# A change to a kernel

A Trainium2 kernel in raw Bass. Each change is traced through the code before it is run; then its result is given, and at the end why.

## The inputs

From the reference program:

~~~python
D_MODEL = 1024
BATCH = 1
SEQ = 256
DEPTH = 2
N_MIXERS = 4
EPS = 1e-6
Q_BLOCK = 128
CHUNK = 128
MLA_HEADS = 8
MLA_NOPE = 128
MLA_ROPE = 64
MLA_V = 128
MLA_Q_LORA = 384
MLA_KV_LORA = 256
ROPE_THETA = 10000.0
DIFF_HEADS = 8
DIFF_HD = D_MODEL // (2 * DIFF_HEADS)
MLSTM_HEADS = 8
MLSTM_QK = D_MODEL // 2 // MLSTM_HEADS
MLSTM_V = D_MODEL // MLSTM_HEADS
RET_HEADS = D_MODEL // 256
RET_QK = 256
RET_V = 2 * D_MODEL // RET_HEADS
FFN_HIDDEN = 2816
CONV_W = 3
DEPTH_2 = 1
HEAD_DIM = 64
MOBA_HEADS = 8
MOBA_BLOCK = 256
MOBA_TOPK = 3
DSA_HEADS = 8
DSA_MAX_TOPK = 256
IDX_HEADS = 8
IDX_DIM = 64
N_GROUPS = 4
EXPERTS_PER_GROUP = 8
N_EXPERTS = N_GROUPS * EXPERTS_PER_GROUP
EXPERT_TOPK = 2
EXPERT_FF = 512
DISPATCH_BLOCK = 256
Q_CHUNK = 128
RMS_EPS = 1e-6
NEG = -1e30
MOBA_WIDTH = MOBA_HEADS * HEAD_DIM
DSA_WIDTH = DSA_HEADS * HEAD_DIM
IDX_SCALE = (IDX_HEADS * IDX_DIM) ** -0.5
IN_COLS = sum(IN_SIZES)
SPLIT_POINTS = tuple(int(v) for v in np.cumsum(IN_SIZES)[:-1])
def setup_inputs(seed=0):
    out = dict(first_inputs(seed))
    for name, value in second_inputs(seed + 1).items():
        if name != "x":
            out[name + "_2"] = value
    return out
def setup_inputs(seed=0):
    import zlib
    import numpy as np
    out = dict(_drawn_inputs(seed))
    spreads = {}
    factors = {'ffn_conv_b': 3.262,
     'diff_subln_g': 3.859,
     'g_mix_2': 4.96,
     'g_ffn_2': 4.033,
     'b_group_2': 8.0,
     'b_expert_2': 8.0,
     'g_final_2': 2.836}
    for name, (base, spread) in spreads.items():
        noise = np.random.default_rng([zlib.crc32(name.encode()), seed]).standard_normal(out[name].shape)
        drawn = base * np.exp(spread * noise) if base else spread * noise
        out[name] = __import__('jax').numpy.asarray(drawn.astype(out[name].dtype))
    for name, factor in factors.items():
        out[name] = (out[name] * factor).astype(out[name].dtype)
    return out
~~~

## The kernel

This version passes the check below. Parts that the changes do not touch are left out, as marked.

~~~python
from contextlib import ExitStack
import numpy as np
import concourse.bass as bass
from concourse import mybir
F32 = mybir.dt.float32
F32R = mybir.dt.float32r
I32 = mybir.dt.int32
ALU = mybir.AluOpType
ACT = mybir.ActivationFunctionType
AX = mybir.AxisListType.X
P = 128
S = 256
NT = S // P
D = 1024
KT = D // P
EPS = 1e-6
# ... lines 17 to 66 left out
QKV = ["q0", "k0", "q1", "k1", "q2", "v0", "k2", "v1", "q3", "v2", "k3", "v3"]
# ... lines 68 to 154 left out
def build(nc, A, cst, out):
    G, A_, BANK, TURNS, W = plan()
    ctx = ExitStack()
    with ctx:
# ... lines 159 to 182 left out
        st = sb("st", [P, 64])
# ... lines 184 to 186 left out
        def view(at, n):
            return room[:, at:at + n]
# ... lines 189 to 253 left out
        h_ready, h_squares = sem("h_ready"), sem("h_squares")
        eps_set, sums_ready, guessed = sem("eps_set"), sem("sums_ready"), sem("guessed")
# ... lines 256 to 310 left out
        def _(sp):
            def load(p, moves, turn=0):
                if p >= RING:
                    sp.wait_ge(low_ready, p - RING + 1 + TURN * turn)
                for dst, src in moves:
                    sp.dma_start(dst, src).then_inc(piece_here[p % RING], 16)
# ... lines 317 to 324 left out
            def rows_on(dst, src):
                sp.dma_start(dst, src.rearrange("(r m) -> r m", m=P)).then_inc(s_rows, 16)
            def pre_gains(n, src):
                if n:
                    sp.wait_ge(xn_ready, 4 * n)
                sp.dma_start(gpre[:, :], src.partition_broadcast(P)).then_inc(gpre_here, 16)
            def post_gains(n, src):
# ... lines 332 to 335 left out
                sp.dma_start(gpost[:, :], src.partition_broadcast(P)).then_inc(gpost_here, 16)
# ... lines 337 to 409 left out
            for name, at in [("qi", 3072), ("ki", 3584), ("qa", 0), ("ka", 512), ("va", 1024), ("qb", 1536),
                             ("kb", 2048), ("vb", 2560)]:
                if name == "ki":
                    weights(W[name], w_in[:, at:at + 72], [(0, 8, 0, 72)])
                else:
                    weights(W[name], w_in[:, at:at + 512], two)
# ... lines 416 to 418 left out
            for x, at in [("a", 3656), ("b", 4680)]:
                for n in range(2):
                    weights(W["g" + x] + 2 * n, w_in[:, at + 512 * n:at + 512 * n + 512], two)
# ... lines 422 to 479 left out
        def _(pe):
# ... lines 481 to 495 left out
            def transposes(g, blocks):
                b = begin(g)
                at = 0
                for n, src in enumerate(blocks):
                    rows, cols = src.shape[0], src.shape[1]
                    ins = pe.transpose(b[0:cols, at:at + rows], src, ident[0:rows, 0:rows])
                    if n == 0 and len(blocks) > 1:
                        behind(ins)
                    at += rows
# ... lines 505 to 522 left out
            def by_token(g0, p0, x, k_counts, widths, order=None, k_from=0, k_all=None):
# ... lines 524 to 527 left out
                for n, ks in enumerate(k_counts):
# ... lines 529 to 531 left out
                    for ct in sorted(cols, key=lambda ct: group[ct]):
                        c, t = ct
                        at = sum(widths[:c])
                        if k0 == 0:
                            begin(group[ct])
                        for k in range(ks):
                            k_tile(k0 + k)
                            first, ins = product(bank[BANK[group[ct]]][:, 0:widths[c]],
                                                 [y[:, k0 + k, t * P:t * P + P] for y in x],
                                                 [y[:, k, at:at + widths[c]] for y in w],
# ... lines 542 to 560 left out
            def attention(name, q_of, k_of, values, by_tokens, ready, beside=None):
                heads, maps = STAGES[name]
                sc, tr, ou = A_[name]
                for s in range(heads + 3):
# ... lines 565 to 590 left out
                    if s >= 3:
                        hd = s - 3
                        moved(pe, tr[hd])
                        if by_tokens:
                            b = bank[BANK[ou[hd]]] if hd % 2 else begin(ou[hd])
                            for t in range(NT):
                                at = S * (hd % 2) + t * P
                                for k in range(NT):
                                    ins = pe.matmul(b[:, at:at + P], pT[:, hd % 2, k, t * P:t * P + P],
                                                    values(hd, k), start=k == 0, stop=k == NT - 1)
                        else:
# ... lines 602 to 604 left out
                            at = 64 * (hd % 2) if m == 64 else 0
                            for k in range(NT):
                                ins = pe.matmul(b[at:at + m, 0:S], v[k], pT[:, hd % 2, k, :],
# ... lines 608 to 799 left out
            for hd in range(8):
                b = begin(G["index"] + hd)
                at = 64 * (hd % 2)
                for t in range(NT):
                    ins = pe.matmul(b[:, t * S:t * S + S], qiT[at:at + 64, hd // 2, t * P:t * P + P],
                                    kiT[at:at + 64, :], start=True, stop=True)
# ... lines 806 to 964 left out
        def _(act):
# ... lines 966 to 975 left out
            def squares(dst, src, junk, done, scale=1.0):
                act.activation(junk, src, ACT.Square, scale=scale, accum_out=dst).then_inc(done, 1)
            def h_sums(site, dst=16, junk=None):
# ... lines 979 to 985 left out
                guess(st[:, dst:dst + 2], st[:, 0:2], D)
            def guess(dst, sums, width):
                act.activation(dst, sums, ACT.Abs_reciprocal_sqrt, bias=eps_t[:, 0:1],
                               scale=1.0 / width).then_inc(guessed, 1)
# ... lines 990 to 993 left out
            def copy(g, dst, src, func=ACT.Copy, scale=1.0):
                full(act, g)
                act.activation(dst, src, func, scale=scale).then_inc(bank_moved[BANK[g]], 1)
            def high_part(g, dst, src, scale=1.0):
                full(act, g)
                act.activation(dst, src, ACT.Copy, scale=scale).then_inc(x_high, 1)
# ... lines 1000 to 1004 left out
            def tiles(g, dst, t, n, scale=1.0):
                copy(g, dst[:, 0:n, t * P:t * P + P], bank[BANK[g]][:, 0:n * P].rearrange("p (a b) -> p a b", b=P), scale=scale)
# ... lines 1007 to 1169 left out
            def head_out(g, hd, b):
                if hd % 2:
                    full(act, g)
                    for x in range(4):
                        at = 2 * (hd - 1) + x
                        squares(ss_o[:, at:at + 1], b[:, P * x:P * x + P], score[:, x // 2, P * (x % 2):P * (x % 2) + P],
# ... lines 1176 to 1193 left out
            split(W["qa"] + 3)
            for t in range(NT):
                g = G["ki_t"] + t
                copy(g, kiT[:, t * P:t * P + P], bank[BANK[g]][:, 0:P])
            split(W["qa"] + 4)
            for hd in range(8):
                if hd >= 2:
                    act.wait_ge(scored, hd - 1)
                g = G["index"] + hd
                full(act, g)
                act.activation(relu[:, hd % 2, :], bank[BANK[g]][:, :], ACT.Relu).then_inc(bank_moved[BANK[g]], 1)
            for name, behind, dst in [("qa", "ka", qaT), ("va", "va", va), ("ka", "va", kaT),
                                      ("qb", "kb", qbT)]:
                split(W[behind] + 3)
                for t in range(NT):
                    if name[0] == "v":
                        g = G[name] + t
                        copy(g, dst[:, t, :], bank[BANK[g]][:, :], scale=st[:, 28 + t:29 + t])
                    else:
                        tiles(G[name + "_t"] + t, dst, t, 4, HD_SCALE if name == "ka" else 1.0)
            def hyb_beside(s):
                split(min(W["vb"] + s + 3, W["pa"] + max(s // 2 - 2, 0) if s < 14 else W["pb"] + 3))
                if s == 0:
                    for t in range(NT):
                        tiles(G["kb_t"] + t, kbT, t, 4, HD_SCALE)
                elif s == 1:
                    for t in range(NT):
                        copy(G["vb"] + t, vb[:, t, :], bank[BANK[G["vb"] + t]][:, :], scale=st[:, 28 + t:29 + t])
                elif s in (3, 5, 7, 9):
                    n = s // 2 - 1
                    for t in range(NT):
                        g = G[("ga0", "ga1", "gb0", "gb1")[n]] + t
                        copy(g, (siga, sigb)[n // 2][:, t, 512 * (n % 2):512 * (n % 2) + 512], bank[BANK[g]][:, :],
                             ACT.Sigmoid, st[:, 28 + t:29 + t])
            def half_head(g, hd, b):
                at = 64 * (hd % 2)
                high_part(g, (hh, xh)[hd // 8][at:at + 64, hd % 8 // 2, :], b[at:at + 64, 0:S])
            attention("hyb_att", True, half_head, hyb_beside)
            split(W["pb"] + 3)
            high_tiles("mix_t", TILE_HALVES, 4)
            split(W["end"])
            h_sums(5)
            for t in range(NT):
                tiles(G["x5"] + t, xT, t, 4)
            load_table(ACT.Exp)
            for n in range(2):
                act.wait_ge(logits_max, n + 1)
                act.activation(r_exp[n], r_dif[n], ACT.Exp).then_inc(logits_exp, 1)
            def pair(n):
                act.wait_ge(h1_full, 1 + n)
                act.activation(silu, bank[0][:, :], ACT.Silu).then_inc(silu_ready, 1)
                act.wait_ge(hidT_full, 1 + n)
                act.activation(hidT.rearrange("p a b -> p (a b)"), bank[0][:, :], ACT.Copy).then_inc(hidT_ready, 1)
                for hf in range(2):
                    act.wait_ge(y_full, 2 * n + (1 + hf))
                    act.activation(yh[:, 512 * hf:512 * hf + 512], bank[1 + hf][:, :], ACT.Copy).then_inc(y_high, 1)
            act.wait_ge(flag_ready, 1)
            over = act.value_load(flag[0:1, 0:1], min_val=0, max_val=1)
            with act.Fori(0, NP) as i:
                pair(i)
            with act.If(over):
                with act.Fori(NP, ROUNDS * NP) as n:
                    pair(n)
                act.wait_ge(last_added, 4 * ROUNDS)
            load_table(ACT.Abs_reciprocal_sqrt)
            for n, (t, hf) in enumerate(HALVES):
                act.wait_ge(last_added, n + 1)
                squares(st[:, 2 + 2 * t + hf:3 + 2 * t + hf], h[:, t, 512 * hf:512 * hf + 512],
                        view(512 * n, 512), last_squares)
            act.wait_ge(last_sums, 1)
            guess(st[:, 16:18], st[:, 18:20], D)
            act.wait_ge(gained, 5)
            for hf in range(2):
                x = xn[:, 1, 512 * hf:512 * hf + 512]
                act.activation(x, x, ACT.Copy, scale=st[:, 17:18]).then_inc(out_ready[1], 1)
        @block.vector
        def _(dve):
            steps = [0]
            def link(ins):
                steps[0] += 1
# ... lines 1274 to 1286 stand in the diff
            def blocks(ap, n):
                return ap[:, 0:n * P].rearrange("p (a b) -> p a b", b=P)
            x_parts = [0]
            def low_part(g, low_, high_, src, scale=None):
                x_parts[0] += 1
                dve.wait_ge(x_high, x_parts[0])
                if scale is None:
                    ins = dve.tensor_tensor(low_, src, high_, ALU.subtract)
                else:
                    ins = dve.scalar_tensor_tensor(low_, src, scale, high_, ALU.mult, ALU.subtract)
                ins.then_inc(bank_moved[BANK[g]], 1)
            def low_tiles(name, order, n, first=0, scale=None):
                for i, (t, q) in enumerate(order):
                    g = G[name] + i
                    x = [y[:, first + n * q:first + n * q + n, t * P:t * P + P] for y in (xl, xh)]
                    low_part(g, x[0], x[1], blocks(bank[BANK[g]], n), scale)
            def normed(site, by_rows=False):
                dve.wait_ge(h_squares, 2 * site + 2)
                refined(st[:, 16:18], st[:, 0:2])
                dve.wait_ge(gpre_here, 16 * (site + 1))
                for t, q in HALVES:
                    x = slice(512 * q, 512 * q + 512)
                    if by_rows:
                        dst = blocks(xn[:, t, x], 4)
                        src, g = (y.rearrange("p (d k) -> p k d", k=KT)[:, 4 * q:4 * q + 4, :] for y in (h[:, t, :], gpre[:, :]))
                    else:
                        dst, src, g = xn[:, t, x], h[:, t, x], gpre[:, x]
                    dve.scalar_tensor_tensor(dst, src, st[:, 16 + t:17 + t], g, ALU.mult, ALU.mult).then_inc(xn_ready, 1)
            def x_transposed(name, site):
                normed(site)
                low_tiles(name, HALVES, 4)
            def x_gained(name, site):
                dve.wait_ge(gpre_here, 16 * (site + 1))
                for t, q in HALVES:
                    dve.wait_ge(*((h_ready, 2 * (site - 1) + t + 1) if site else (s_x, 32)))
                    x = slice(512 * q, 512 * q + 512)
                    dve.tensor_tensor(xn[:, t, x], h[:, t, x], gpre[:, x], ALU.mult).then_inc(xn_ready, 1)
                low_tiles(name, HALVES, 4)
                dve.wait_ge(h_squares, 2 * site + 2)
                refined(st[:, 28:30], st[:, 0:2])
                dve.tensor_copy(st[:, 30:32], st[:, 28:30]).then_inc(scales_ready, 1)
            def post(site, banks, ring_groups):
                dve.wait_ge(gpost_here, 16 * (site + 1))
                for n, b in enumerate(banks):
                    t, hf = divmod(n, 2)
                    dve.wait_ge(post_squares, 4 * site + n + 1)
                    ins = dve.tensor_tensor(xn[:, t, 512 * hf:512 * hf + 512], bank[b][:, :],
                                            gpost[:, 512 * hf:512 * hf + 512], ALU.mult)
                    ins.then_inc(bank_moved[b] if ring_groups else vec, 1)
                if not ring_groups:
                    steps[0] += 4
                sums = st[:, 2:6].rearrange("p (t h) -> p t h", h=2)
                dve.tensor_tensor(st[:, 18:20], sums[:, :, 0], sums[:, :, 1], ALU.add).then_inc(sums_ready, 1)
                dve.wait_ge(sums_ready, site + 1)
                refined(st[:, 16:18], st[:, 18:20])
                for g in ring_groups or []:
                    moved(dve, g)
                for t in range(NT):
                    dve.scalar_tensor_tensor(h[:, t, :], xn[:, t, :], st[:, 16 + t:17 + t], h[:, t, :],
                                             ALU.mult, ALU.add).then_inc(h_ready, 1)
            rotations = []
            def turned():
                if len(rotations) > 1:
                    moved(dve, rotations[-2])
                return rt[:, len(rotations) % 2]
            def rope(g, t, nh, dst, off=0):
                swapped = turned()
                rotations.append(g)
                x = bank[BANK[g]][:, off:off + nh * HD]
                src = x.rearrange("p (h two d) -> p h two d", two=2, d=32)
                t2 = swapped[:, 0:nh * HD].rearrange("p (h two d) -> p h two d", two=2, d=32)
                cb = cos[:, t, :].unsqueeze(1).to_broadcast([P, nh, HD])
                scale = st[:, 28 + t:29 + t]
                xr = x.rearrange("p (h d) -> p h d", d=HD)
                for y in range(2):
                    sb_ = sin[:, t, 32 * y:32 * y + 32].unsqueeze(1).to_broadcast([P, nh, 32])
                    ins = dve.scalar_tensor_tensor(t2[:, :, y, :], src[:, :, 1 - y, :], scale, sb_, ALU.mult, ALU.mult)
                link(ins)
                link(dve.scalar_tensor_tensor(xr, xr, scale, cb, ALU.mult, ALU.mult))
                a, b = x, swapped[:, 0:nh * HD]
                if nh == 1:
                    a, b = (y.unsqueeze(1).to_broadcast([P, 2, HD]) for y in (a, b))
                dve.tensor_tensor(dst, a, b, ALU.add).then_inc(bank_moved[BANK[g]], 1)
            exps_done = [0]
            def attention(name, bias=None, output=None, beside=None):
                heads, maps = STAGES[name]
                sc, tr, ou = A_[name]
                for s in range(heads + 4):
                    if s < heads:
                        c = s % 2
                        for j in range(maps):
                            g = sc[s, j]
                            full(dve, g)
                            src = bank[BANK[g]][:, :].rearrange("p (t k) -> p t k", t=NT)
                            if bias:
                                ap, factor = bias(s)
                                ins = dve.scalar_tensor_tensor(sc_sb[:, c, j], ap, factor, src, ALU.mult, ALU.subtract)
# ... lines 1384 to 1388 left out
                                src = sc_sb[:, c, j]
                            ins = dve.tensor_reduce(att[:, 1, c, j, :], src, AX, ALU.min)
# ... lines 1391 to 1393 left out
                    if 1 <= s <= heads:
# ... lines 1395 to 1401 left out
                        for t in range(NT):
                            p0, r0 = prob(hd, 0, maps, t), att[:, 3, c, 0, t:t + 1]
                            ins = dve.tensor_scalar(p0, p0, r0, None, ALU.mult, ALU.add, accum_out=att[:, 0, c, 0, t:t + 1])
                        if maps == 2:
# ... lines 1406 to 1410 left out
                            for t in range(NT):
                                p0 = prob(hd, 0, maps, t)
                                ins = dve.scalar_tensor_tensor(p0, bank[BANK[g]][:, t * S:t * S + S], att[:, 3, c, 1, t:t + 1],
                                                               p0, ALU.mult, ALU.add)
# ... lines 1415 to 1420 left out
            dve.memset(eps_t[:, 0:1], EPS).then_inc(eps_set, 1)
# ... lines 1422 to 1445 left out
            def rotated_queries(n):
# ... lines 1447 to 1450 left out
                src = bank[BANK[g]][:, 0:2 * P]
                c = cos.unsqueeze(2).to_broadcast([P, NT, 2, HD])
                for y in range(2):
                    s_ = sin[:, :, 32 * y:32 * y + 32].unsqueeze(2).to_broadcast([P, NT, 2, 32])
                    d, x = (z.rearrange("p (t h two d) -> p t h two d", t=NT, h=2, two=2) for z in (r1, src))
                    ins = dve.tensor_tensor(d[:, :, :, y, :], x[:, :, :, 1 - y, :], s_, ALU.mult)
                link(ins)
                x = src.rearrange("p (t h d) -> p t h d", t=NT, h=2)
                link(dve.tensor_tensor(x, x, c, ALU.mult))
                dve.tensor_tensor(mla_rr[:, :, P * n:P * n + P], r3(src, b=P), r3(r1, b=P),
                                  ALU.add).then_inc(bank_moved[BANK[g]], 1)
# ... lines 1462 to 1479 left out
            def tile(n, b, par):
                x, u = [fbuf[b][a] for a in range(2)], [bank[b][:, a * S:a * S + S] for a in range(2)]
                dve.wait_ge(centre, 2 * n + 2)
                for a in range(2):
                    ins = dve.scalar_tensor_tensor(x[a][:, 1:S], u[a][:, 0:S - 1], par(0, a), x[a][:, 1:S],
                                                   ALU.mult, ALU.add)
                ins.then_inc(conv_step, 1)
                dve.wait_ge(conv_step, n + 1)
                for a in range(2):
                    ins = dve.scalar_tensor_tensor(x[a][:, 0:S - 1], u[a][:, 1:S], par(2, a), x[a][:, 0:S - 1],
                                                   ALU.mult, ALU.add)
                ins.then_inc(conv_done, 1)
                dve.wait_ge(g_squared, n + 1)
                dve.scalar_tensor_tensor(fbuf[b][2], u[0], 1.0, x[0], ALU.add, ALU.mult).then_inc(g_inner, 1)
                dve.wait_ge(tanhed, n + 1)
                dve.scalar_tensor_tensor(u[0], u[1], 1.0, x[0], ALU.add, ALU.mult).then_inc(g_half, 1)
# ... lines 1496 to 1516 left out
            dve.tensor_reduce(st[:, 10:12], lp, AX, ALU.add).then_inc(lam_dots, 1)
            dve.wait_ge(lam_exps, 1)
            link(dve.tensor_tensor(st[:, 14:15], st[:, 12:13], st[:, 13:14], ALU.subtract))
            link(dve.tensor_scalar(st[:, 14:15], st[:, 14:15], LAM_INIT, -1.0, ALU.add, ALU.mult))
# ... lines 1521 to 1563 left out
            for hd in range(8):
                moved(dve, G["index"] + hd)
                for t in range(NT):
# ... lines 1567 to 1569 left out
                    else:
                        ins = dve.scalar_tensor_tensor(score[:, t, :], r_, wi[:, t, hd:hd + 1], score[:, t, :],
                                                       ALU.mult, ALU.add)
                ins.then_inc(scored, 1)
                dve.wait_ge(scored, hd + 1)
            link(dve.tensor_tensor(score[:, :, :], score[:, :, :], caus, ALU.add))
            for name, last in [("ka", "qa"), ("qb", "ka"), ("kb", "qb")]:
                rotate(name, last)
            def output(g, hd, b):
                at = 64 * (hd % 2)
                low_, high_ = ((hl, hh), (xl, xh))[hd // 8]
                low_part(g, low_[at:at + 64, hd % 8 // 2, :], high_[at:at + 64, hd % 8 // 2, :], b[at:at + 64, 0:S])
            def hyb_beside(s):
# ... lines 1583 to 1589 left out
                if s == 7:
                    link(dve.tensor_scalar(selm, work[0], -2e38, -NEG, ALU.is_le, ALU.mult))
                    link(dve.scalar_tensor_tensor(selm, selm, NEG, caus, ALU.add, ALU.add))
# ... lines 1593 to 1607 left out
            for t in range(NT):
# ... lines 1609 to 1616 left out
                dve.tensor_tensor(siga[:, t, :], siga[:, t, :],
                                  mtmp[:, 2 * t:2 * t + 2, :].rearrange("p a b -> p (a b)"), ALU.add).then_inc(mixed_ready, 1)
            low_tiles("mix_t", TILE_HALVES, 4)
            for t in range(NT):
                for hf in range(2):
# ... lines 1622 to 1624 left out
                    dve.tensor_tensor(x, x, bank[BANK[g]][:, :], ALU.add).then_inc(bank_moved[BANK[g]], 1)
# ... lines 1626 to 1632 left out
            link(dve.tensor_scalar(w8, cs[:, C_IOTA:C_IOTA + 8], -1.0, 8.0, ALU.mult, ALU.add))
            for t in range(NT):
                g = G["router"] + t
                full(dve, g)
                dve.tensor_tensor(lg[:, t, :], bank[BANK[g]][:, 0:NG + NE], br[:, :], ALU.add).then_inc(bank_moved[BANK[g]], 1)
                moved(dve, g)
            def minus_max(dst, src, top, n):
                link(dve.tensor_reduce(top, src, AX, ALU.max))
                return dve.tensor_tensor(dst, src, spread(top, NT, n), ALU.subtract)
# ... lines 1642 to 1650 left out
            link(dve.tensor_reduce(r_top[2], r_exp[0], AX, ALU.add))
# ... lines 1652 to 1656 left out
            link(dve.tensor_reduce(r_sel, r_prod.rearrange("p t g e -> p t e g"), AX, ALU.add))
            minus_max(r_dif[1], r_sel, r_top[0], EPG).then_inc(logits_max, 1)
            dve.wait_ge(logits_exp, 2)
            for n in range(2):
                link(minus_max(r_dif[1], r_exp[1], r_top[3 + n], EPG))
                first_max(r_hot[1 + n], r_dif[1], r_top[0], EPG)
                if n == 0:
                    link(dve.scalar_tensor_tensor(r_exp[1], r_hot[1], -4.0, r_exp[1], ALU.mult, ALU.add))
            link(dve.tensor_tensor(r_top[0], r_top[3], r_top[4], ALU.add))
# ... lines 1666 to 1670 left out
            link(dve.tensor_tensor(r_sel, r_sel, r_dif[1], ALU.add))
            link(dve.tensor_tensor(r_hot[1], r_hot[1], r_hot[2], ALU.add))
            for dst, src in [(gate, r_sel), (mask, r_hot[1])]:
                for t in range(NT):
                    ins = dve.tensor_tensor(dst[:, t].rearrange("p (g e) -> p g e", g=NG),
                                            r_hot[0][:, t, :].unsqueeze(2).to_broadcast([P, NG, EPG]),
                                            src[:, t, :].unsqueeze(1).to_broadcast([P, NG, EPG]), ALU.mult)
# ... lines 1678 to 1681 left out
            link(dve.scalar_tensor_tensor(posm, bank[BANK[g]][:, 0:2 * NE].rearrange("p (t e) -> p t e", t=NT), 1.0, mask,
                                          ALU.add, ALU.mult))
            link(dve.tensor_scalar(posm, posm, -1.0, None, ALU.add))
# ... lines 1685 to 1717 left out
            def added(n0):
                for n, (t, hf) in enumerate(HALVES):
                    dve.wait_ge(moe_full, n0 + (n + 1))
                    x = h[:, t, 512 * hf:512 * hf + 512]
                    dve.tensor_tensor(x, x, bank[4 + 2 * t + hf][:, :], ALU.add).then_inc(last_added, 1)
# ... lines 1723 to 1734 left out
            with dve.If(over):
                with dve.Fori(1, ROUNDS) as r:
                    dve.tensor_scalar(posm, posm, -float(CAP), None, ALU.add).then_inc(pos_step, 1)
# ... lines 1738 to 1751 left out
            dve.tensor_tensor(st[:, 18:20], sums[:, :, 0], sums[:, :, 1], ALU.add).then_inc(last_sums, 1)
# ... lines 1753 to 1778 left out
~~~

## The check

Each version is built for the chip and then run in the instruction-level simulator with its race detector on. The run must end, and the outputs must be finite and agree with the reference within bounds. A version can fail by a data race, a semaphore race, a deadlock, NaN or inf, wrong values, a read of memory that it has not written, or a refusal by the build. The simulator fills memory that was never written with NaN and refuses most reads of bytes that still belong to an earlier tile.

## Change 1, to the kernel above

~~~diff
--- before.py
+++ after.py
@@ -1274,13 +1274,18 @@
                 ins.then_inc(vec, 1)
                 dve.wait_ge(vec, steps[0])
             def refined(dst, src, width=D, n=2):
-                v2, a = st[:, 32:32 + n], st[:, 48:48 + n]
-                dve.tensor_scalar(v2, src, -0.5 / width, -0.5 * EPS, ALU.mult, ALU.add)
+                v2, a = ([st[:, at + x:at + x + 1] for x in range(n)] for at in (32, 48))
+                y = [dst[:, x:x + 1] for x in range(n)]
+                for x in range(n):
+                    dve.tensor_scalar(v2[x], src[:, x:x + 1], -0.5 / width, -0.5 * EPS, ALU.mult, ALU.add)
                 guesses[0] += 1
                 dve.wait_ge(guessed, guesses[0])
-                link(dve.tensor_tensor(a, dst, dst, ALU.mult))
-                link(dve.tensor_tensor(a, a, v2, ALU.mult))
-                link(dve.scalar_tensor_tensor(dst, a, 1.5, dst, ALU.add, ALU.mult))
+                for x in range(n):
+                    ins = dve.tensor_scalar(a[x], y[x], y[x], v2[x], ALU.mult, ALU.mult)
+                link(ins)
+                for x in range(n):
+                    ins = dve.tensor_scalar(y[x], a[x], 1.5, y[x], ALU.add, ALU.mult)
+                link(ins)
             guesses = [0]
             def spread(ap, *shape):
                 return ap.unsqueeze(len(ap.shape)).to_broadcast([P, *shape])
~~~

### Trace

1. The diff has one hunk, in `refined(dst, src, width=D, n=2)`.
   - `v2` and `a` change from two `[P, n]` slices of `st` (columns 32.. and 48..) to lists of n `[P, 1]` columns. `y` is a list of the columns of `dst`.
   - The `v2` computation becomes n `tensor_scalar` instructions, with no increment on any of them.
   - `dve.wait_ge(guessed, guesses[0])` stays.
   - `link(a = dst*dst)` and `link(a = a*v2)` become n `tensor_scalar(a[x], y[x], y[x], v2[x], MULT, MULT)`, with one `link` on the last.
   - The final `scalar_tensor_tensor` becomes n `tensor_scalar(y[x], a[x], 1.5, y[x], ADD, MULT)`, with one `link` on the last.
   - Three links become two. No PSUM bank or other semaphore changes.

2. Arithmetic. Old: v2 = -0.5*(sum/width + EPS), a = y*y, a = a*v2, y = (a+1.5)*y. New: a = (y*y)*v2, y = (a+1.5)*y. For a mean square m, v2 = -m/2, so y becomes y*(1.5 - m*y*y/2) in both versions, with the same operation order. The values agree if every read sees its producer's result.

3. Columns and bounds. For n=2, `v2` is columns 32 and 33 and `a` is columns 48 and 49, in `st = sb("st", [P, 64])`. The printed callers use `st[:, 16:18]` or `st[:, 28:30]` for dst, and `st[:, 0:2]` or `st[:, 18:20]` for src. None of these overlaps the temporaries. Calls in omitted lines cannot be checked.

4. Operand legality. `y[x]` and `v2[x]` are `[P, 1]` columns used as pointer scalars. The Trainium skill's page on DVE scalar operands gives a pointer scalar as one value per partition and asks that two of them in one instruction share a dtype. The kernel already shares `st` between ACT scales and DVE scalars, and in the printed callers both scalars are columns of that one tensor, so their dtypes match. All operands start at partition 0, so no quadrant issue arises. An immediate 1.5 beside a pointer scalar is one scalar of each kind, and the immediate is fp32 anyway.

5. Accounting for `vec`. `link` adds one to `steps[0]`, increments `vec` once and waits for `steps[0]`. The new code makes two link calls, and both the Python count and the increments drop by one together. If `steps[0]` is 10 on entry, the waits are for 11 and 12, each met by its own instruction. In `post` without ring groups, four `vec` increments are matched by `steps[0] += 4`, so the following link waits for those as well. The count holds. `guesses[0]` still rises once per call and matches one `guess` on ACT.

6. Does the second stage read a finished `a`? The loop writes a[0] and a[1], and `link(ins)` is attached to a[1]. Vector is a strict FIFO engine, and this code already uses the last instruction of a pair as the signal for both, as in `rope` with its two writes to `t2`. The wait stands before the first `y` update, so y[0] reads a[0] and y[1] reads a[1] behind it. This edge closes.

7. Does the caller read a finished `dst`? The final link is on the last column, and its wait precedes the return. In `x_gained` the next instruction is `tensor_copy(st[:, 30:32], st[:, 28:30])`, and in `normed` it is the use of `st[:, 16 + t:17 + t]`. Both are behind that wait.

8. In-place use of `y[x]`. The last instruction reads `y[x]` as pointer scalar and writes the same column, one element per partition. The only element's output depends on that loaded scalar, so no later element needs the old value. Earlier reads of `y[x]` are in the `a` instructions, which the link has finished.

9. Does anything order the `v2` write before its read? First printed shape, `x_gained` at site 0:
   - DVE waits `h_squares >= 2`.
   - DVE issues v2[0] = f(st[:,0:1]) to column 32, with no increment.
   - DVE issues v2[1] to column 33, with no increment.
   - DVE waits `guessed >= guesses[0]`.
   - DVE issues a[0], which reads column 32 as a pointer scalar.
   - DVE issues a[1], which reads column 33.
   No `vec` wait lies between the writes and the reads.

10. In the old order, `a = dst*dst` came after `v2`, did not read it, and carried a link. Its wait therefore covered the completion of the earlier `v2` instruction before `a*v2` read it. The merge removes exactly that link.

11. Can `guessed` supply the order transitively? It is incremented only by ACT in `guess`: `act.activation(dst, sums, ACT.Abs_reciprocal_sqrt, ...).then_inc(guessed, 1)`. For `x_gained` and `normed`, its input is `st[:, 0:2]`, the squares' sums. For `post`, the input sums are announced by DVE with `sums_ready`, incremented by the `tensor_tensor` before `refined` starts, hence before `v2` is issued. Neither `v2` instruction increments anything, and DVE issues no later instruction with an increment before its `guessed` wait, so ACT cannot have waited for them. `guessed` may already be satisfied when DVE reaches the wait. It orders y, not v2.

12. Does program order on Vector suffice? The Trainium skill's Vector engine page says the DRAIN does not make a same-engine read-after-write safe, and that a `[P,1]` result used as the next op's per-partition scalar is read stale. It also says one intervening DVE op removed the effect when measured. With n=2, v2[1] stands between v2[0] and its reader, and a[0] stands between v2[1] and its reader, so silicon might return right values here. That spacing is timing and not a semaphore edge, and the check runs a race detector.

13. Does the rest of the kernel rely on bare order for such reads? It waits on its own increments: `sums_ready` after the addition in `post`, `conv_step` between the two updates of `x[a]`, `moved(dve, g)` after writing `lg`, and `scored` after each head's accumulation. The unordered read of columns 32 and 33 has no such wait.

14. Later printed calls repeat step 9 with the same columns. Overwriting `v2` on the next call is safe, because the previous call's links finished its readers. No new wait cycle exists, and no unwritten memory is read if the race resolves in program order.

15. Weighing. Arithmetic, counts, legality and the `a` and `dst` edges hold. The fault is the read of `v2[x]` after a wait only on ACT's `guessed`, present from the first `refined` call on every schedule. Stale values would be a consequence of it, and the detector should meet the unordered pair first. The remaining chance of a pass is that the detector accepts same-engine order with an instruction in between. The forecast is a data race on `st` columns 32 and 33.

Verdict before the run: it fails with a data race (chance of passing: 10 in 100).

### Result

The version failed with a data race.

~~~text
RaceCondition: Single-core race (core 0)
READ(st) without proper synchronization with prior op WRITE(st) which is DVE instruction #10, but this READ is only synchronized with DVE instructions through #5.
Prior Instruction I-10518 : DVE TensorScalarPtr wait:S[h_squares]>=2 out=[dt.float32@st_set+32:[[64, 128], [1, 1]]] in=[dt.float32@st_set:[[64, 128], [1, 1]], -0.00048828125, -0.0000005] op0=AluOpType.mult reverse0=False op1=AluOpType.add reverse1=False apply_transpose=False is_tensor_scalar_addr=False is_scalar_tensor_tensor=False is_tensor_tensor_scan=False negate_second_output=False 
Current Instruction I-10521 : DVE TensorScalarPtr wait:S[guessed]>=1 out=[dt.float32@st_set+48:[[64, 128], [1, 1]]] in=[dt.float32@st_set+28:[[64, 128], [1, 1]], dt.float32@st_set+28:[[64, 128], [1, 1]], dt.float32@st_set+32:[[64, 128], [1, 1]]] op0=AluOpType.mult reverse0=False op1=AluOpType.mult reverse1=False apply_transpose=False is_tensor_scalar_addr=False is_scalar_tensor_tensor=False is_tensor_tensor_scan=False negate_second_output=False 
~~~

## Trying a fix

Steps 9 and 10 found this fault. I-10518, DVE instruction #10, writes v2[0] at `st_set+32`; I-10521 reads it behind `guessed>=1`, synchronized with DVE only through #5. The two `v2` writes need an awaited `vec` increment.

~~~diff
--- before.py
+++ after.py
@@ -1278,5 +1278,6 @@
                 y = [dst[:, x:x + 1] for x in range(n)]
                 for x in range(n):
-                    dve.tensor_scalar(v2[x], src[:, x:x + 1], -0.5 / width, -0.5 * EPS, ALU.mult, ALU.add)
+                    ins = dve.tensor_scalar(v2[x], src[:, x:x + 1], -0.5 / width, -0.5 * EPS, ALU.mult, ALU.add)
+                link(ins)
                 guesses[0] += 1
                 dve.wait_ge(guessed, guesses[0])
~~~

The new link waits for the last `v2` write, and the earlier columns finish before it on the in-order engine, so every `a[x]` reads behind a `vec` wait. Count and increments rise together, back to three per call as in the passing version. The wait needs only Vector's own increments, so no cycle with ACT forms. What remains is a second fault in a left-out caller, with another width or n, which the first race may have hidden. Chance of passing: 93 in 100.

The patched version passed the check.

The pass confirms that a `link` on the last `v2` write closes the reported race and that no second fault stops the check; it does not show what a chip does, as the patched version was not run on one. The patch cures the fault with a real wait. It gives up the drop from three links to two, while the fused product stays. The forecast's doubt about callers was a guess at left-out lines.

## Why change 1 failed

The rule that decides the case is the detector's: a Vector read of what an earlier Vector instruction wrote needs an explicit drain or a wait on a completion of that write or of a later Vector compute instruction. A wait on another engine's semaphore helps only if that engine had waited, directly or through other engines, for such a completion before its increment.

Before the change, the `vec` wait of `link(dve.tensor_tensor(a, dst, dst, ALU.mult))` gave this protection, although that instruction did not read `v2`.

Harm on a chip is unclear. The Trainium skill's Vector page says a `[P,1]` scalar operand can be read stale without a semaphore, but that one intervening DVE op removed the effect when measured. With n=2 one op does stand between each write and its read. Not run on a chip.

The trace in hindsight. The forecast of a data race was right, and for the real cause. The message names only column 32; that column 33 has the same fault follows from the code. Steps 9 to 11 decided it, and the pass of the patched version bears them out.

One slip, in step 2: "v2 = -m/2" with m a mean square drops EPS; the code gives -(m + EPS)/2 in both versions, so the conclusion of equal arithmetic stands.

The failing run settles step 15's doubt whether the detector accepts same-engine order with an instruction in between. The message names column 32, where `v2[1]` stands between write and read, so it does not. Calls in left-out lines, which step 3 could not check, raised no fault in the patched version's run. Step 12's reading of silicon remains not run.

To carry over. When linked Vector instructions are fused, list every earlier write that the removed link's wait covered, including writes it did not itself read, and find another wait on a Vector compute instruction's completion or an explicit drain before each reader; a wait on another engine's semaphore helps only if that engine had waited, directly or through other engines, for the write or for a later Vector compute instruction's completion.
